# A change to a kernel

A Trainium2 kernel in Tile. Each change is traced through the code before it is run; then its result is given, and at the end why.

## The inputs

From the reference program:

~~~python
D_MODEL = 1024
BATCH = 1
SEQ = 512
DEPTH = 2
N_MIXERS = 2
N_GLA_LAYERS = (DEPTH + 1) // 2
N_ATTN_LAYERS = DEPTH // 2
GRID_W = 64
GLA_HEADS = 4
GLA_KEY_DIM = D_MODEL // 2
GLA_VAL_DIM = D_MODEL
GLA_DK = GLA_KEY_DIM // GLA_HEADS
GLA_DV = GLA_VAL_DIM // GLA_HEADS
GLA_GATE_RANK = 16
GLA_GATE_NORMALIZER = 16.0
GLA_CHUNK = 64
GLA_IN_DIM = 2 * GLA_KEY_DIM + 2 * GLA_VAL_DIM + 2 * GLA_GATE_RANK
ATTN_HEAD_DIM = 128
ATTN_Q_HEADS = D_MODEL // ATTN_HEAD_DIM
ATTN_KV_HEADS = 2
ATTN_GROUP = ATTN_Q_HEADS // ATTN_KV_HEADS
ATTN_QKV_DIM = (ATTN_Q_HEADS + 2 * ATTN_KV_HEADS) * ATTN_HEAD_DIM
QUERY_BLOCK = 128
ROPE_THETA = 10000.0
ROPE_PAIRS_PER_AXIS = ATTN_HEAD_DIM // 4
D_FF = 2816
CONV_WIDTH = 3
NORM_EPS = 1e-6
kernel_name = 'hybrid_gla_gqa2drope_convffn_encoder'
_drawn_inputs = setup_inputs
def setup_inputs(seed: int = 0) -> dict:
    key = jax.random.key(seed)
    ks = jax.random.split(key, 20)
    nrm = lambda k, shape, s: jax.random.normal(k, shape, jnp.float32) * s
    NG, NA = N_GLA_LAYERS, N_ATTN_LAYERS
    return {
        'x': nrm(ks[0], (BATCH, SEQ, D_MODEL), 1.0),
        'norm_mix': 1.0 + nrm(ks[1], (DEPTH, D_MODEL), 0.01),
        'norm_ffn': 1.0 + nrm(ks[2], (DEPTH, D_MODEL), 0.01),
        'gla_w_in': nrm(ks[3], (NG, D_MODEL, GLA_IN_DIM), D_MODEL ** -0.5),
        'gla_w_gate_up_f': nrm(ks[4], (NG, GLA_GATE_RANK, GLA_KEY_DIM), GLA_GATE_RANK ** -0.5),
        'gla_b_gate_f': nrm(ks[5], (NG, GLA_KEY_DIM), 0.1),
        'gla_w_gate_up_b': nrm(ks[6], (NG, GLA_GATE_RANK, GLA_KEY_DIM), GLA_GATE_RANK ** -0.5),
        'gla_b_gate_b': nrm(ks[7], (NG, GLA_KEY_DIM), 0.1),
        'gla_norm': 1.0 + nrm(ks[8], (NG, GLA_DV), 0.01),
        'gla_w_out': nrm(ks[9], (NG, GLA_VAL_DIM, D_MODEL), GLA_VAL_DIM ** -0.5),
        'attn_w_qkv': nrm(ks[10], (NA, D_MODEL, ATTN_QKV_DIM), D_MODEL ** -0.5),
        'attn_q_norm': 1.0 + nrm(ks[11], (NA, ATTN_HEAD_DIM), 0.01),
        'attn_k_norm': 1.0 + nrm(ks[12], (NA, ATTN_HEAD_DIM), 0.01),
        'attn_w_out': nrm(ks[13], (NA, ATTN_Q_HEADS * ATTN_HEAD_DIM, D_MODEL),
                          (ATTN_Q_HEADS * ATTN_HEAD_DIM) ** -0.5),
        'ffn_w_up': nrm(ks[14], (DEPTH, D_MODEL, 2 * D_FF), D_MODEL ** -0.5),
        'ffn_w_conv': nrm(ks[15], (DEPTH, CONV_WIDTH, 2 * D_FF), CONV_WIDTH ** -0.5),
        'ffn_b_conv': nrm(ks[16], (DEPTH, 2 * D_FF), 0.01),
        'ffn_w_down': nrm(ks[17], (DEPTH, D_FF, D_MODEL), D_FF ** -0.5),
    }
def setup_inputs(seed=0):
    import zlib
    import numpy as np
    out = dict(_drawn_inputs(seed))
    spreads = {}
    factors = {'norm_mix': 4.313,
     'norm_ffn': 5.795,
     'gla_b_gate_f': 2.853,
     'gla_b_gate_b': 2.903,
     'gla_norm': 8.0,
     'attn_q_norm': 38.552,
     'attn_k_norm': 45.035,
     'ffn_b_conv': 16.48}
    for name, (base, spread) in spreads.items():
        noise = np.random.default_rng([zlib.crc32(name.encode()), seed]).standard_normal(out[name].shape)
        drawn = base * np.exp(spread * noise) if base else spread * noise
        out[name] = __import__('jax').numpy.asarray(drawn.astype(out[name].dtype))
    for name, factor in factors.items():
        out[name] = (out[name] * factor).astype(out[name].dtype)
    return out
~~~

## The kernel

This version passes the check below. Parts that the changes do not touch are left out, as marked.

~~~python
import collections
from contextlib import ExitStack
import concourse.bass as bass
from concourse import mybir
from concourse._compat import with_exitstack
from concourse.masks import make_identity, make_lower_triangular
F32 = mybir.dt.float32
F32R = mybir.dt.float32r
U8 = mybir.dt.uint8
AF = mybir.ActivationFunctionType
ALU = mybir.AluOpType
P = 128
S = 512
D = 1024
KC = D // P
NT = S // P
EPS = 1e-6
GH, DK, DV = 4, 128, 256
CHUNK = 64
QH, HD = 8, 128
DFF = 2816
FC = DFF // P
SEG_BANKS = (("acc", "acc", "pt", "pt"), ("s", "s", "acc", "acc"), ("acc", "pt", "pt", "s"), ("s", "acc", "acc", "acc"))
GATE_STEPS, GATE_LAG = (1, 3, 5, 7, 10, 12, 15, 17), 2
LAGS = (5, 6)
Q_STEPS = {1: (0, (4,) * 4), 2: (4, (3, 3, 2, 2, 2, 2, 2)), 3: (11, (2,) * 8)}
Q_READY = {1: (4, (3, 3, 2, 1, 1, 0, 1)), 2: (11, (3, 2, 2, 1, 1, 1, 0, 1)), 3: (19, (3, 2, 2, 1, 1, 1, 0, 1))}
O_STEPS = (20, 22, 24, 27, 30, 33, 34, 34, 35, 35, 36, 37)
NQ, NPART = 4, 2
PLAIN = ([(c, k) for c in range(4) for k in range(16, 20)] + [(c, k) for c in range(4) for k in (20, 21)]
         + [(c, k) for c in range(4, 8) for k in range(16, 22)])
DOWN_AFTER = {9: 0, 17: 1}
SEVEN = (4, 6, 12, 14, 18, 20)
PC_NORM = 0
PC_BG = PC_NORM + 32
PC_QK = PC_BG + 8
PC_GN = PC_QK + 4
PC_N = PC_GN + 2
@with_exitstack
def hybrid_encoder_kernel(
    ctx: ExitStack,
    tc,
    xT: bass.AP,
    par: bass.AP,
    conv: bass.AP,
    w_gate: bass.AP,
    rope: bass.AP,
    scan_mask: bass.AP,
    w_vg: bass.AP,
    w_r: bass.AP,
    w_kq: bass.AP,
# ... lines 52 to 58 left out
):
    nc = tc.nc
    pe, act, dve, pool, sync = nc.tensor, nc.scalar, nc.vector, nc.gpsimd, nc.sync
    mm = pe.matmul
    cp = ctx.enter_context(tc.tile_pool(name="cp", bufs=1))
    sp = ctx.enter_context(tc.tile_pool(name="sp", bufs=1))
    pp = ctx.enter_context(tc.tile_pool(name="pp", bufs=1, space=bass.MemoryType.PSUM))
    uid = [0]
    def nm(s):
        uid[0] += 1
        return f"{s}{uid[0]}"
    PS = {"acc": 3, "s": 2, "pt": 2, "po": 1}
    def bank(tag, n):
        return pp.tile([P, S], F32, tag=tag, bufs=PS[tag], name=nm(n))
    def pair(tag, bufs, dt, n):
        return sp.tile([P, 2 * S], dt, tag=tag, bufs=bufs, name=nm(n))
    def big(dt, n):
        return pair("g", 22, dt, n)
    def tmp(tag, n, w=S):
        return sp.tile([P, w], F32, tag=tag, bufs={"u": 4, "t": 6, "sq": 3}[tag], name=nm(n))
    def tiny(w, n, tag="tiny"):
        return sp.tile([P, 8], F32, tag=tag, bufs={"tiny": 36, "tiny2": 4}[tag], name=nm(n))[:, :w]
    x = [cp.tile([P, S], F32, name=f"x{c}") for c in range(KC)]
    prm = cp.tile([P, PC_N], F32, name="prm")
    class Weights:
        def __init__(self):
            self.todo, self.made, self.raw, self.by_dma, self.pending = [], {}, {}, [], []
            self.sums, self.last, self.fine = {}, None, []
        def add(self, src, strips=None, pieces=2, by=None):
            for i in strips or range(src.shape[0]):
                self.todo += [(src, i, h) for h in range(pieces)]
                if pieces > 2:
                    self.sums[id(src), i] = by
        def make(self, key):
            src, i, h = key
            if h == 0 and (id(src), i) not in self.raw:
                t = sp.tile([P, 4 * S], F32, tag="raw", bufs=2, name=nm("raw"))
                n = 4 if any(src is a and i < m for a, m in self.fine) else 1
                for q in range(n):
                    sl = slice(q * 4 * S // n, (q + 1) * 4 * S // n)
                    sync.dma_start(t[:, sl], src[i, :, sl])
                self.raw[id(src), i] = t
            if (id(src), i) in self.sums:
                self.made[id(src), i, h] = self.summed(self.raw[id(src), i], h, self.sums[id(src), i])
                return
            r = self.raw[id(src), i][:, h * 2 * S : (h + 1) * 2 * S]
            hi, lo = pair("wh", 3, F32R, "wh"), pair("wl", 3, F32R, "wl")
            if any(src is a and i < n for a, n in self.by_dma):
                act.activation(hi, r, AF.Copy)
                act.activation(lo, r, AF.Copy, scale=-1.0)
                self.pending.append((lo, r))
            else:
                self.split(hi, lo, r, 2 if src is w_vg and i < 2 else 1, src is w_vg and i == 0 and h == 0)
            self.made[id(src), i, h] = (hi, lo)
        def summed(self, raw, h, by):
            a21, a11, a12, a22 = (raw[:, n * S : (n + 1) * S] for n in range(4))
            if h == 0:
                r = tmp("t", "sum")
                with tc.issue_after(self.last.ins) if self.last else ExitStack():
                    by.tensor_tensor(r, a21, a11, ALU.add)
                    by.tensor_tensor(a21, a21, a22, ALU.add)
                hi, lo = pair("wh", 3, F32R, "wh"), pair("wl", 3, F32R, "wl")
                for sl, y in ((slice(0, S), r), (slice(S, 2 * S), a11)):
                    act.activation(hi[:, sl], y, AF.Copy)
                    dve.tensor_tensor(lo[:, sl], y, hi[:, sl].bitcast(F32), ALU.subtract)
                return hi, lo
            if h == 1:
                by.tensor_tensor(a11, a21, a11, ALU.add)
                r = raw[:, : 2 * S]
            elif h == 2:
                r = raw[:, 2 * S :]
            else:
                r = tmp("sq", "sum4")
                by.tensor_tensor(r, a11, a12, ALU.add)
                hi, lo = (sp.tile([P, S], F32R, tag="sq", bufs=3, name=nm(n)) for n in ("wh4", "wl4"))
                act.activation(hi, r, AF.Copy)
                self.last = dve.tensor_tensor(lo, r, hi.bitcast(F32), ALU.subtract)
                return hi, lo
            if h == 1:
                t = sp.tile([P, 4 * S], F32R, tag="ring", bufs=1, name=nm("ring"))
                hi, lo = t[:, : 2 * S], t[:, 2 * S :]
            else:
                hi, lo = pair("wh", 3, F32R, "wh"), pair("wl", 3, F32R, "wl")
            if h == 2:
                act.activation(hi, r, AF.Copy)
                act.activation(lo, r, AF.Copy, scale=-1.0)
                self.pending.append((lo, r))
            else:
                act.activation(hi, r, AF.Copy)
                dve.tensor_tensor(lo, r, hi.bitcast(F32), ALU.subtract)
            return hi, lo
        def flush(self):
            for lo, r in self.pending:
                pool.dma_start(lo.bitcast(F32), r, accum_op=ALU.add)
            self.pending = []
        def split(self, hi, lo, r, pieces, first):
            n = 2 * S // pieces
            for q in range(pieces):
                sl = slice(q * n, (q + 1) * n)
                if first and q == 0:
                    dve.tensor_copy(hi[:, sl], r[:, sl])
                else:
                    act.activation(hi[:, sl], r[:, sl], AF.Copy)
                dve.tensor_tensor(lo[:, sl], r[:, sl], hi[:, sl].bitcast(F32), ALU.subtract)
        def half(self, src, n, ahead=1):
            return self.piece(src, n // 2, n % 2, ahead)
        def piece(self, src, i, h, ahead):
            key = (id(src), i, h)
            self.flush()
            while key not in self.made:
                self.make(self.todo.pop(0))
            self.ahead(ahead - len(self.made) + 1)
            return self.made.pop(key)
        def ahead(self, n):
            while self.todo and n > 0:
                self.make(self.todo.pop(0))
                n -= 1
    W = Weights()
    up = [w_up[i] for i in range(2)]
    down_w = [w_down[i] for i in range(2)]
    def add_up(layer, chunks):
        for m in chunks:
            W.add(up[layer], (m,), 4 if m in SEVEN else 2, pool)
    def add_ffn(layer):
        first = 0
        for m, part in DOWN_AFTER.items():
            add_up(layer, range(first, m + 1))
            W.add(down_w[layer], range(part * NQ, (part + 1) * NQ), 4, dve)
            at = len(W.todo) - 4 * NQ - 1
            W.todo[at : at + 2] = W.todo[at + 1], W.todo[at]
            first = m + 1
        add_up(layer, range(first, FC))
        W.add(down_w[layer], range(NPART * NQ, down_w[layer].shape[0]))
    for a in (w_vg, w_kq, w_gout):
        W.add(a)
    add_ffn(0)
    qk_order = [w_akq[i : i + 1] for i in range(w_akq.shape[0])]
    for a in qk_order[:2] + [w_av] + qk_order[2:] + [w_aout]:
        W.add(a)
    add_ffn(1)
    W.by_dma += [(a, 1) for a in qk_order + [w_av]] + [(w_aout, 2)]
    W.fine += [(a, 1) for a in qk_order[2:]] + [(w_aout, 4), (up[1], 2)]
    act.dma_start(prm, par)
    raw = [sp.tile([P, 4 * S], F32, tag="raw", bufs=2, name=f"first{i}") for i in range(2)]
    for c in range(KC):
        r = slice((c % 4) * S, (c % 4 + 1) * S)
        sync.dma_start(x[c], xT[c * P : (c + 1) * P, :])
        sync.dma_start(raw[c // 4][:, r], w_vg[c // 4, :, r])
        W.raw[id(w_vg), c // 4] = raw[c // 4]
    eye = tmp("u", "eye")[:, :P]
    make_identity(nc, eye)
    identr = cp.tile([P, P], F32R, name="ident")
    dve.tensor_copy(identr, eye)
    ident = identr.bitcast(F32)
    two = tmp("u", "two")
    dve.memset(two[:, :P], 2.0 ** -5)
    dve.memset(two[:, P : 2 * P], -(2.0 ** -6))
# ... lines 216 to 218 left out
    halfneg = cp.tile([P, 8], F32, name="halfneg")
    dve.tensor_copy(halfneg, warm[:, :8])
    ones = cp.tile([P, 1], F32, name="ones")
    dve.memset(ones, 1.0 / D)
    bd = cp.tile([P, 2], F32, name="bd")
    dve.memset(bd, 0.0)
    dve.memset(bd[0:64, 0:1], 1.0 / HD)
    dve.memset(bd[64:128, 1:2], 1.0 / HD)
    def rsqrt_eps(src, w, n, scale=None, tag="tiny"):
        t = tiny(w, n, tag)
        if scale is None:
            dve.tensor_scalar(t, src, EPS, None, ALU.add)
        else:
            dve.tensor_scalar(t, src, scale, EPS, ALU.mult, ALU.add)
        r = tiny(w, n, tag)
        pool.tensor_tensor(r, t, halfneg[:, :w], ALU.pow)
        return r
    def bcast_rows(cols):
        ps = bank("po", "bc")
        for j in range(NT):
            pe.transpose(ps[:, j * P : (j + 1) * P], cols[j], ident)
        return ps
    class Norm:
        def __init__(self, idx):
            self.idx = idx
            self.ss = None
            self.hl = [None] * KC
            self.done = 0
        def chunk(self, c, late=False):
            self.high(c)
            self.low(c)
            if not late:
                self.square(c)
        def weight(self, c):
            return prm[:, PC_NORM + self.idx * KC + c : PC_NORM + self.idx * KC + c + 1]
        def high(self, c):
            t = pair("xhl", 8, F32R, "xhl")
            act.activation(t[:, :S], x[c], AF.Copy, scale=self.weight(c))
            self.hl[c] = (t[:, :S], t[:, S:])
        def low(self, c):
            hi, lo = self.hl[c]
            dve.scalar_tensor_tensor(lo, x[c], self.weight(c), hi.bitcast(F32), ALU.mult, ALU.subtract)
        def square(self, c):
            q = tmp("sq", "sq")
            act.activation(q, x[c], AF.Square)
            if self.ss is None:
                self.ss = q
            else:
                dve.tensor_tensor(self.ss, self.ss, q, ALU.add)
            self.done += 1
        def tokens(self):
            assert self.done == KC
            ps = bank("po", "ms")
            for j in range(NT):
                mm(ps[:, j : j + 1], self.ss[:, j * P : (j + 1) * P], ones, start=True, stop=True)
            self.ms = ps[:, :NT]
            r = rsqrt_eps(self.ms, NT, "rtok")
            self.rtok = cp.tile([P, NT], F32, name=nm("rtok"))
            dve.tensor_copy(self.rtok, r)
        def rows(self):
            b = bcast_rows([self.rtok[:, j : j + 1].to_broadcast([P, P]) for j in range(NT)])
            self.R = sp.tile([P, S], F32, tag="R", bufs=1, name=nm("R"))
            dve.tensor_copy(self.R, b)
    def mm3(ps, wh, wl, mh, ml, start, stop):
        mm(ps, wh, mh, start=start, stop=False)
        mm(ps, wh, ml, start=False, stop=False)
        return mm(ps, wl, mh, start=False, stop=stop)
    def feature_steps(wh, wl, hl, ps):
        for k in range(KC):
            sl = slice(k * P, (k + 1) * P)
            last = mm3(ps, wh[:, sl], wl[:, sl], *hl[k], k == 0, k == KC - 1)
            if k == 2:
                W.flush()
            yield last
    def feature_tile(*a):
        for last in feature_steps(*a):
            pass
        return last
    def token_steps(src, i0, hl, ps, width, per_half):
        for hf in range(KC // per_half):
            wh, wl = W.half(src, i0 + hf)
            late = src is w_vg and i0 > 0 and hf == 0
            for kk in range(per_half):
                todo = [(kk, j, i) for j in range(NT - late) for i in range(3)]
                if late and kk == 1:
                    todo += [(k, NT - 1, i) for k in range(2) for i in range(3)]
                if src is w_vg and i0 + hf * per_half + kk < 2:
                    todo.sort(key=lambda a: a[2])
                for a, j, i in todo:
                    k, sl = hf * per_half + a, slice(a * width, (a + 1) * width)
                    mm(ps[j][:, :width], hl[k][i == 2][:, j * P : (j + 1) * P], (wl if i == 1 else wh)[:, sl],
                       start=k == 0 and i == 0, stop=k == KC - 1 and i == 2)
                if kk == 1:
                    W.flush()
                yield
    def token_tiles(*a):
        for _ in token_steps(*a):
            pass
    def out_steps(src, hl, nxt, late):
        pss, ws = {}, {}
        def part(ng, ks):
            if ng not in pss:
                pss[ng] = [bank("s" if ng % 2 else "acc", "op") for _ in range(2)]
            for k in ks:
                hf, kk = divmod(k, 4)
# ... lines 324 to 332 left out
        def end(ng):
            for n in range(2):
                c = ng * 2 + n
                dve.tensor_tensor(x[c], x[c], pss[ng][n], ALU.add)
                nxt.chunk(c)
# ... lines 338 to 345 left out
    def gla(norm, nxt):
# ... lines 347 to 354 left out
        g = [big(F32, "g") for _ in range(NT)]
        def seg(i, between=None):
            ps = [bank(tag, "vg") for tag in SEG_BANKS[i]]
            for n, _ in enumerate(token_steps(w_vg, i * 4, norm.hl, ps, S, 2)):
                if between is not None:
                    between(n)
            return ps
        def seg_out(ps, dst, h):
            for j in range(NT):
                o = dst[j][:, h * S : (h + 1) * S]
                r = norm.rtok[:, j : j + 1]
                dve.tensor_scalar(o, ps[j], r, None, ALU.mult)
# ... lines 367 to 372 left out
        smask = cp.tile([P, P], U8, name="smask")
# ... lines 374 to 376 left out
        cw = cp.tile([P, 2 * 2 * FC * 4], F32, name="cw")
        rraw = sp.tile([P, KC * 32], F32, tag="sq", bufs=3, name="rraw")
# ... lines 379 to 384 left out
        graw = sp.tile([P, 4 * S], F32, tag="raw", bufs=2, name="graw")
# ... lines 386 to 397 left out
        rst = sp.tile([P, S], F32R, tag="t", bufs=6, name="rst")
        act.activation(rst, rf, AF.Copy)
        dve.tensor_tensor(rst[32:64, :], rf[32:64, :], rst[32:64, :].bitcast(F32), ALU.subtract)
        EK, FK = {}, {}
# ... lines 402 to 437 left out
        def beside(n):
            for lag in (GATE_LAG, 0):
                if n - lag in GATE_STEPS:
                    next(gates[GATE_STEPS.index(n - lag)], None)
# ... lines 442 to 445 left out
        def kproj(h):
            kqt = big(F32, "kq")
            psk = bank("acc" if h else "pt", "k")
            for last in feature_steps(*W.half(w_kq, 2 * h), norm.hl, psk):
                yield last, kqt
            dve.tensor_tensor(kqt[:, S:], psk, norm.R, ALU.mult)
        def whole(steps):
            for res in steps:
                pass
            return res
        def qproj(h, kqt):
            psq = bank("acc" if h else "pt", "q")
            last = feature_tile(*W.half(w_kq, 2 * h + 1), norm.hl, psq)
            dve.scalar_tensor_tensor(kqt[:, :S], psq, DK ** -0.5, norm.R, ALU.mult, ALU.mult)
            return last
        ORDERS = ([0, 1, 2], [3, 2, 1])
        def f32r(tag, n):
            return sp.tile([P, S], F32R, tag=tag, bufs={"u": 4, "t": 6}[tag], name=nm(n))
        def keys(h, kqt):
            ends = big(F32, "end")
            ends = [ends[:, :S], ends[:, S:]]
            for d in range(2):
                e, f = EK[h, d], ends[d]
                on_dve = dve.tensor_tensor(e[:, S:], e[:, S:], kqt[:, S:], ALU.mult)
                sup = slice(0, 3) if d == 0 else slice(1, 4)
                v3 = lambda t: t.rearrange("p (s t) -> p s t", t=P)[:, sup, :]
                pool.tensor_tensor(v3(f), v3(e[:, S:]), FK[h, d][:, sup].rearrange("p (s o) -> p s o", o=1)
                                   .to_broadcast([P, 3, P]), ALU.mult)
            return ends, on_dve
        def factors(h, kqt):
            for d in range(2):
                e = EK[h, d]
                dve.tensor_tensor(e[:, :S], e[:, :S], kqt[:, :S], ALU.mult)
        def rows(h, ends, last):
            res = []
            for d, order in enumerate(ORDERS):
                kt = bank("pt", "kt")
                for i, s in enumerate(order):
                    with tc.issue_after(last.ins):
                        last = pe.transpose(kt[:, i * P : (i + 1) * P], ends[d][:, s * P : (s + 1) * P], ident)
                hi, lo = f32r("t", "kth")[:, : 3 * P], f32r("u", "ktl")[:, : 3 * P]
                act.activation(hi, kt[:, : 3 * P], AF.Copy)
                dve.tensor_tensor(lo, kt[:, : 3 * P], hi.bitcast(F32), ALU.subtract)
                res.append((hi, lo))
            return res, last
        def inner(h, last):
            banks = []
            for d in range(2):
                e = EK[h, d]
                b = bank("acc", "in")
                for s in range(NT):
                    o = s * P
                    with tc.issue_after(last.ins):
                        last = mm(b[:, o : o + P], e[:, S + o : S + o + P], e[:, o : o + P], start=True, stop=True)
                banks.append(b)
            return banks, last
        def masked(banks):
            at = tmp("t", "at")
            act.activation(at, banks[0], AF.Copy)
            at3 = at.rearrange("p (s c) -> p s c", c=P)
            msk = smask.rearrange("p (o c) -> p o c", o=1).to_broadcast([P, NT, P])
            dve.copy_predicated(at3, msk, banks[1].rearrange("p (s c) -> p s c", c=P))
            hi, lo = f32r("u", "ath"), f32r("u", "atl")
            act.activation(hi, at, AF.Copy)
            on_dve = dve.tensor_tensor(lo, at, hi.bitcast(F32), ALU.subtract)
            return hi, lo, on_dve
        def values(h):
            t = sp.tile([P, 4 * S], F32R, tag="ring", bufs=1, name=nm("vr"))
            for s in range(NT):
                r = v[s][:, h * DV : (h + 1) * DV]
                hi = t[:, s * DV : (s + 1) * DV]
                act.activation(hi, r, AF.Copy)
                dve.tensor_tensor(t[:, 2 * S + s * DV : 2 * S + (s + 1) * DV], r, hi.bitcast(F32), ALU.subtract)
            return [(t[:, s * DV : (s + 1) * DV], t[:, 2 * S + s * DV : 2 * S + (s + 1) * DV]) for s in range(NT)]
        def outer(h, kts, at, vs, last):
            st, og = {}, []
            for d, order in enumerate(ORDERS):
                kh, kl = kts[d]
                sa = tmp("t", "sa")
                sb = tmp("t", "sb") if d == 0 else st["b"]
                st["b"] = sb
                step = 1 if d == 0 else -1
                kv = bank("acc", "kv")
                kv2 = bank("acc" if d else "po", "kv2")
                place = [kv[:, :DV], kv[:, DV:], kv2[:, :DV]]
                slot = [sa[:, :DV], sa[:, DV:], sb[:, d * DV : (d + 1) * DV]]
                for i, s in enumerate(order):
                    sl = slice(i * P, (i + 1) * P)
                    with tc.issue_after(last.ins):
                        last = mm3(place[i], kh[:, sl], kl[:, sl], *vs[s], True, True)
                act.activation(slot[0], place[0], AF.Copy)
                for i in (1, 2):
                    on_dve = dve.scalar_tensor_tensor(slot[i], slot[i - 1], FK[h, d][:, order[i] : order[i] + 1],
                                                      place[i], ALU.mult, ALU.add)
                for i, s in enumerate(order):
                    st[d, s + step] = slot[i]
            for s in range(NT):
                if s % 2 == 0:
                    bo = bank("pt" if h == GH - 1 else "s", "o")
                og.append(bo[:, (s % 2) * DV : (s % 2 + 1) * DV])
                sl = slice(s * P, (s + 1) * P)
                for i, (l, r) in enumerate(((at[0], vs[s][0]), (at[0], vs[s][1]), (at[1], vs[s][0]))):
                    last = mm(og[s], l[:, sl], r, start=s % 2 == 0 and i == 0, stop=False, skip_group_check=True)
            return st, og, last, on_dve
        gr = {}
        def outputs(h, st, og, last):
            for s in reversed(range(NT)):
                parts = [(EK[h, d][:, s * P : (s + 1) * P], st[d, s]) for d in range(2) if (d, s) in st]
                for i, (l, r) in enumerate(parts):
                    with tc.issue_after(last.ins):
                        last = mm(og[s], l, r, start=False, stop=i == len(parts) - 1, skip_group_check=True)
            return last
        def gated(h, og, after=None):
            oss = tiny(4, "oss")
            for s in range(NT):
                junk = tmp("sq", "junk", DV)
                act.activation(junk, og[s], AF.Square, accum_out=oss[:, s : s + 1])
            ors = rsqrt_eps(oss, NT, "ors", 1.0 / DV)
            gr[h] = big(F32R, "gr")
            for s in range(NT):
                r = g[s][:, h * DV : (h + 1) * DV]
                with tc.issue_after(after.ins) if after else ExitStack():
                    dve.scalar_tensor_tensor(r, og[s], ors[:, s : s + 1], r, ALU.mult, ALU.mult)
                pool.dma_start(gr[h][:, s * DV : (s + 1) * DV].bitcast(F32), r)
        def tail(h, last=None):
            t3 = gr.pop(h)
            for c in range(2):
                tp = bank("pt", "tp")
                for s in range(NT):
                    with tc.issue_after(last.ins) if last else ExitStack():
# ... lines 576 to 579 left out
                act.activation(t[:, :S], tp, AF.Copy, scale=w)
                dve.scalar_tensor_tensor(t[:, S:], tp, w, t[:, :S].bitcast(F32), ALU.mult, ALU.subtract)
                oh[2 * h + c] = (t[:, :S], t[:, S:])
        _, kqt = whole(kproj(0))
# ... lines 584 to 586 left out
        last = qproj(0, kqt)
        for h in range(GH):
            factors(h, kqt)
            if h == 0:
                steps = kproj(1)
                for _ in range(3):
                    last, kqt = next(steps)
                banks, last = inner(h, last)
                kts, last = rows(h, ends, last)
# ... lines 596 to 619 left out
                    tail(h - 1, last)
                with tc.issue_after(last.ins):
                    last = qproj(h + 1, kqt)
        last = outputs(GH - 1, st, og, last)
        gated(GH - 1, og)
        osteps = out_steps(w_gout, oh, nxt, (range(6), (6, 7)))
        for i in range(12):
            if i == 4:
                tail(GH - 2)
            next(osteps)
        sync.dma_start(cw, conv)
        tail(GH - 1)
        for _ in osteps:
            pass
        return cw
    def ffn(layer, norm, cw, nxt):
        w_dn = down_w[layer]
        ahead = {(m + i // 2, i % 2): n for m in DOWN_AFTER for i, n in ((-1, 2), (0, 2), (1, 5))}
        ahead.update({(m - 1, t): 2 for m in SEVEN for t in range(2)})
        plain = {}
        down = []
        quads = {}
        inputs = []
        def plain_up(m):
            pss = []
            for t in range(2):
                ps = bank("s" if t else "acc", "up")
                feature_tile(*W.half(up[layer], 2 * m + t, ahead.get((m, t), 1)), norm.hl, ps)
                pss.append(ps)
                if t == 0 and m in DOWN_AFTER:
                    down.append(down_part(DOWN_AFTER[m]))
                    next(down[-1])
                if m == 0 and t == 0:
                    norm.tokens()
                elif m == 0:
                    norm.rows()
            for ps in pss:
                u = tmp("u", "u")
                dve.tensor_tensor(u, ps, norm.R, ALU.mult)
                yield u
        def product(pieces, src, strip, pairs, i, dst, start):
            h, o = PLACE[i]
            if h not in pieces:
                pieces[h] = W.piece(src, strip, h, 3)
            wh, wl = pieces[h]
            for j, p in enumerate(pairs):
                sl = slice(o + j * P, o + (j + 1) * P)
                mh, ml = p[i]
                for a, (w, m) in enumerate(((wh, mh), (wh, ml), (wl, mh))):
                    mm(dst, w[:, sl], m, start=start and j == 0 and a == 0, stop=j == len(pairs) - 1 and a == 2,
                       skip_group_check=True)
            W.flush()
        def seven_up(m):
            pieces = {}
            go = lambda *a: product(pieces, up[layer], m, inputs, *a)
            r1, r2 = (bank("acc", n)[:, :H] for n in ("r1", "r2"))
            go(1, r1, True)
            act.activation(r2, r1, AF.Copy)
            r4 = bank("pt", "r4")[:, :H]
            go(7, r4, True)
            go(6, r2, False)
            r3 = bank("s", "r3")[:, :H]
            act.activation(r3, r2, AF.Copy)
            go(2, r1, False)
            go(5, r2, False)
            c, d = tmp("u", "u"), tmp("u", "u")
            act.activation(d[:, H:], r2, AF.Copy)
            dve.tensor_tensor(c[:, :H], r1, norm.R[:, :H], ALU.mult)
            go(4, r3, False)
            dve.tensor_tensor(d[:, H:], d[:, H:], r4, ALU.add)
            go(3, r2, False)
            act.activation(d[:, :H], r3, AF.Copy)
            dve.tensor_tensor(d[:, :H], d[:, :H], r4, ALU.add)
            dve.tensor_tensor(c[:, H:], r2, norm.R[:, H:], ALU.mult)
            yield c
            dve.scalar_tensor_tensor(d, d, -1.0, norm.R, ALU.mult, ALU.mult)
            yield d
        def act_up(m):
            res = []
            for t, u in enumerate((seven_up if m in SEVEN else plain_up)(m)):
                cc = ((layer * 2 + t) * FC + m) * 4
                w = lambda i: cw[:, cc + i : cc + i + 1]
                y = tmp("t", "y")
                act.activation(y, u, AF.Identity, scale=w(1), bias=w(3))
                dve.scalar_tensor_tensor(y[:, 1:], u[:, : S - 1], w(0), y[:, 1:], ALU.mult, ALU.add)
                dve.scalar_tensor_tensor(y[:, : S - 1], u[:, 1:], w(2), y[:, : S - 1], ALU.mult, ALU.add)
                res.append(y)
            act.activation(res[1], res[1], AF.Silu)
            dve.tensor_tensor(res[0], res[0], res[1], ALU.mult)
            return res[0]
        H = S // 2
        def split(y, t, o=0, n=S):
            act.activation(t[:, o : o + n], y, AF.Copy)
            dve.tensor_tensor(t[:, S + o : S + o + n], y, t[:, o : o + n].bitcast(F32), ALU.subtract)
        def prepare(p, y1, y2):
            q = tmp("t", "q")
            b11, b12, b21, b22 = y1[:, :H], y1[:, H:], y2[:, :H], y2[:, H:]
            pool.tensor_tensor(q[:, :H], b22, b12, ALU.subtract)
            pool.tensor_tensor(b12, b11, b12, ALU.subtract)
            t = [big(F32R, "gu") for _ in range(3)]
            if p % 2 == 0:
                quads["half"] = big(F32R, "gu")
            t4 = quads["half"]
            split(y2, t[1])
            split(y1, t[0])
            dve.scalar_tensor_tensor(q[:, H:], b12, -1.0, b22, ALU.mult, ALU.subtract)
            split(q, t[2])
            dve.scalar_tensor_tensor(b21, q[:, H:], -1.0, b21, ALU.mult, ALU.subtract)
            o = (p % 2) * H
            split(b21, t4, o, H)
            half = lambda a, i: (a[:, i : i + H], a[:, S + i : S + i + H])
            quads[p] = {1: half(t[0], 0), 5: half(t[0], H), 2: half(t[1], 0), 3: half(t[1], H),
                        7: half(t[2], 0), 6: half(t[2], H), 4: half(t4, o)}
        def prepare_input(p):
            y1, y2, q = (tmp("t", n) for n in ("x1", "x2", "q"))
            for i, y in enumerate((y1, y2)):
                act.activation(y, x[2 * p + i], AF.Copy, scale=norm.weight(2 * p + i))
            b11, b12, b21, b22 = y1[:, :H], y1[:, H:], y2[:, :H], y2[:, H:]
            pool.tensor_tensor(q[:, :H], b22, b12, ALU.subtract)
            pool.tensor_tensor(b12, b11, b12, ALU.subtract)
            t = [big(F32R, "xt") for _ in range(2)]
            split(b12, t[0], 0, H)
            dve.scalar_tensor_tensor(q[:, H:], b12, -1.0, b22, ALU.mult, ALU.subtract)
            split(q, t[1])
            dve.scalar_tensor_tensor(b21, q[:, H:], -1.0, b21, ALU.mult, ALU.subtract)
            split(b21, t[0], H, H)
            half = lambda a, i: (a[:, i : i + H], a[:, S + i : S + i + H])
            whole = lambda k, i: tuple(a[:, i : i + H] for a in norm.hl[k])
            inputs.append({1: whole(2 * p, 0), 5: half(t[0], 0), 2: whole(2 * p + 1, 0), 3: whole(2 * p + 1, H),
                           7: half(t[1], 0), 6: half(t[1], H), 4: half(t[0], H)})
        PLACE = {1: (0, S), 7: (0, 0), 6: (1, S), 5: (1, 0), 2: (2, 0), 4: (2, S), 3: (3, 0)}
        def down_part(part):
            pairs = [quads.pop(part * NQ + i) for i in range(NQ)]
            st = [{} for _ in range(NQ)]
            pieces = [{} for _ in range(NQ)]
            go = lambda n, *a: product(pieces[n], w_dn, part * NQ + n, pairs, *a)
            def begin(n):
                r = st[n]
                r[1] = bank("acc", "r1")
                go(n, 1, r[1][:, :H], True)
                r[2] = bank("acc", "r2")
                act.activation(r[2][:, :H], r[1][:, :H], AF.Copy)
            begin(0)
            yield
            for n in range(NQ):
                r, c, d = st[n], x[2 * n], x[2 * n + 1]
                r1, r2 = r[1][:, :H], r[2][:, :H]
                go(n, 6, r2, False)
                r3 = bank("s", "r3")[:, :H]
                act.activation(r3, r2, AF.Copy)
                r4 = bank("pt", "r4")[:, :H]
                go(n, 7, r4, True)
                go(n, 2, r1, False)
                go(n, 5, r2, False)
                r5 = tmp("u", "r5", H)
                act.activation(r5, r2, AF.Copy)
                dve.tensor_tensor(c[:, :H], c[:, :H], r1, ALU.add)
                go(n, 4, r3, False)
                if n + 1 < NQ:
                    begin(n + 1)
                two = lambda a: a.rearrange("p (o t) -> p o t", t=H)
                dve.tensor_tensor(two(d), two(d), two(r4).to_broadcast([P, 2, H]), ALU.subtract)
                dve.tensor_tensor(d[:, H:], d[:, H:], r5, ALU.subtract)
                dve.tensor_tensor(d[:, :H], d[:, :H], r3, ALU.subtract)
                go(n, 3, r2, False)
                dve.tensor_tensor(c[:, H:], c[:, H:], r2, ALU.add)
        def end(c, ps):
            if nxt is not None or c < KC - 1:
                dve.tensor_tensor(x[c], x[c], ps, ALU.add)
                if nxt is not None:
                    nxt.chunk(c)
                else:
                    sync.dma_start(out[c * P : (c + 1) * P, :], x[c])
            else:
                for sl, queue in ((slice(0, S // 2), sync), (slice(S // 2, S), act)):
                    dve.tensor_tensor(x[c][:, sl], x[c][:, sl], ps[:, sl], ALU.add)
                    queue.dma_start(out[c * P : (c + 1) * P, sl], x[c][:, sl])
        held = []
        for m in range(FC):
            held.append(act_up(m))
            if m < KC // 2:
                prepare_input(m)
# ... lines 802 to 804 left out
            if m % 2 == 0:
                continue
            if m < 2 * NQ * NPART:
                prepare(m // 2, *held)
            else:
                for i, y in enumerate(held):
                    t = big(F32R, "gu")
                    split(y, t)
                    plain[m - 1 + i] = (t[:, :S], t[:, S:])
            held = []
        cur, open_ = None, {}
        for u, (c, k) in enumerate(PLAIN):
            if u % 8 == 0:
                cur = W.half(w_dn, NPART * NQ * 2 + u // 8)
            sl = slice((u % 8) * P, (u % 8 + 1) * P)
            if c not in open_:
                open_[c] = bank("s" if c == 3 else "acc", "dn")
            mm3(open_[c], cur[0][:, sl], cur[1][:, sl], *plain[k], k == 2 * NQ * NPART, k == FC - 1)
            if k == FC - 1:
                end(c, open_[c])
    def attention(norm, nxt):
# ... lines 826 to 829 left out
        eps = cp.tile([P, 2 * NT], F32, name="eps")
# ... lines 831 to 833 left out
        def scale_tok(sq, by, keep):
            ps = bank("acc", "hs")
            for j in range(NT):
                mm(ps[:, 2 * j : 2 * j + 2], sq[:, j * P : (j + 1) * P], bd, start=True, stop=True)
            t = tiny(8, "hs", "tiny2")
            dve.scalar_tensor_tensor(by_two(t), by_two(ps[:, :8]), by, by_block(eps[by]), ALU.mult, ALU.add)
            o = cp.tile([P, 8], F32, name=nm(keep))
            pool.tensor_tensor(o, t, halfneg, ALU.pow)
            return o
        def roped(i, wcol, by, keep, tag="acc"):
            pa, pb = bank(tag, "A"), bank(tag, "B")
            yield from feature_steps(*W.half(qk_order[i], 0), norm.hl, pa)
            yield from feature_steps(*W.half(qk_order[i], 1), norm.hl, pb)
            qa, qb = tmp("sq", "qa"), tmp("sq", "qb")
            act.activation(qa, pa, AF.Square)
            act.activation(qb, pb, AF.Square)
            dve.tensor_tensor(qa, qa, qb, ALU.add)
            yield
            wa, wb = prm[:, wcol : wcol + 1], prm[:, wcol + 1 : wcol + 2]
            t = [tmp("u", "rt") for _ in range(4)]
            rt = ((t[0], pa, wa, cos), (t[2], pa, wa, sin), (t[1], pb, wb, sin), (t[3], pb, wb, cos))
            def turned(n):
                dst, src, w, tab = rt[n]
                dve.scalar_tensor_tensor(dst, src, w, tab, ALU.mult, ALU.mult)
            turned(0)
            yield
            sc = scale_tok(qa, by, keep)
            yield
            turned(1)
            yield
            turned(2)
            yield
            yield
            turned(3)
            yield
            res = big(F32, "ry")
            res = [res[:, :S], res[:, S:]]
            sub = dve if tag == "s" or keep == "ksc" else pool
            def head(e):
                r = slice(64 * e, 64 * e + 64)
                sub.tensor_tensor(res[e][0:64, :], t[0][r, :], t[1][r, :], ALU.subtract)
                pool.tensor_tensor(res[e][64:128, :], t[2][r, :], t[3][r, :], ALU.add)
                return res[e]
            return head, sc
        def split(y, tile_):
            act.activation(tile_[:, :S], y, AF.Copy)
            dve.tensor_tensor(tile_[:, S:], y, tile_[:, :S].bitcast(F32), ALU.subtract)
        def whole(gen):
            while True:
                try:
                    next(gen)
                except StopIteration as e:
                    return e.value
# ... lines 887 to 899 left out
        heads = {}
        def qpair(i, tag="acc"):
            head, sc = yield from roped(1 + i, PC_QK, float(HD), "qsc", tag)
            for e in range(2):
                y = head(e)
                yield
                t = big(F32R, "q")
                split(y, t)
                heads[2 * i + e] = (t, sc, e)
                yield
        def run(gen, n):
            for _ in range(n):
                next(gen)
# ... lines 913 to 954 left out
        def shares(h, j, after):
            p, sm, rc = probs[h, j]
            with tc.issue_after(after.ins):
                dve.reciprocal(rc, sm)
            dve.tensor_scalar(p, p, rc, None, ALU.mult)
            probs[h, j] = p
        ring = sp.tile([P, 4 * S], F32R, tag="ring", bufs=1, name=nm("ring"))
        def copy(h, j):
            n = (h * NT + j) % 6
            if n < 4:
                t = ring[:, n * S : (n + 1) * S]
            else:
                t = sp.tile([P, S], F32R, tag="tR"[n - 4], bufs=(6, 1)[n - 4], name=nm("pr"))
            act.dma_start(t.bitcast(F32), probs[h, j])
            probs[h, j] = t
# ... lines 970 to 984 left out
        def mix(h, k):
            if k == 0:
                pos[h] = bank("po", "po")
            vo = k * 256 + (h // 4) * HD
            ph, pl = pts[h][k // 2]
            mm3(pos[h], vh[:, vo : vo + HD], vl[:, vo : vo + HD], ph[:, k % 2, :], pl[:, k % 2, :], k == 0, k == NT - 1)
            if k == NT - 1:
                t = big(F32R, "oT") if h < 4 else pair("xhl", 8, F32R, "oT")
                split(pos[h], t)
                oh[h] = (t[:, :S], t[:, S:])
# ... lines 995 to 1027 left out
def _layout(inputs):
# ... lines 1029 to 1048 left out
    col = np.tile(np.arange(64, dtype=np.float32), 8)
# ... lines 1050 to 1062 left out
    def outw(m):
        return con(ks(m).reshape(KC, P, 4, 2, P).transpose(2, 1, 0, 3, 4).reshape(4, P, 4 * S))
    a["w_gout"] = outw(i["gla_w_out"][0])
    w = i["attn_w_qkv"][0]
    def halves(m):
        n = m.shape[1] // 256
        t = m.reshape(KC, P, n, 2, 2, 64)
        return t.transpose(2, 1, 4, 0, 3, 5).reshape(n, P, 4 * S)
# ... lines 1071 to 1073 left out
    up = i["ffn_w_up"].reshape(2, KC, P, 2, FC, P)
# ... lines 1075 to 1080 left out
    for part in range(NPART):
# ... lines 1082 to 1089 left out
def kernel(**inputs):
# ... lines 1091 to 1097 left out
    for name, a in _layout(inputs).items():
        arrays[f"in_{name}_dram"] = a
        args[name] = nc.dram_tensor(f"in_{name}_dram", a.shape, _mybir.dt.from_np(a.dtype), kind="ExternalInput").ap()
    args["out"] = nc.dram_tensor("out_0_dram", (D, S), _mybir.dt.from_np(_np.dtype("float32")), kind="ExternalOutput").ap()
# ... lines 1102 to 1106 left out
~~~

## The check

Each version is built for the chip and then run in the instruction-level simulator with its race detector on. The run must end, and the outputs must be finite and agree with the reference within bounds. A version can fail by a data race, a semaphore race, a deadlock, NaN or inf, wrong values, a read of memory that it has not written, or a refusal by the build. The simulator fills memory that was never written with NaN and refuses most reads of bytes that still belong to an earlier tile. Tile gives a tile its slot at its first write; tiles of one tag take their slots in the order in which the code first writes them, while other ready work may be reordered; a deadlock over slots is found when the kernel is built.

## Change 1, to the kernel above

~~~diff
--- before.py
+++ after.py
@@ -30,7 +30,7 @@
 PLAIN = ([(c, k) for c in range(4) for k in range(16, 20)] + [(c, k) for c in range(4) for k in (20, 21)]
          + [(c, k) for c in range(4, 8) for k in range(16, 22)])
 DOWN_AFTER = {9: 0, 17: 1}
-SEVEN = (4, 6, 12, 14, 18, 20)
+SEVEN = (5, 12, 18, 20)
 PC_NORM = 0
 PC_BG = PC_NORM + 32
 PC_QK = PC_BG + 8
@@ -83,12 +83,12 @@
     class Weights:
         def __init__(self):
             self.todo, self.made, self.raw, self.by_dma, self.pending = [], {}, {}, [], []
-            self.sums, self.last, self.fine = {}, None, []
-        def add(self, src, strips=None, pieces=2, by=None):
+            self.sums, self.last, self.fine = set(), None, []
+        def add(self, src, strips=None, pieces=2):
             for i in strips or range(src.shape[0]):
                 self.todo += [(src, i, h) for h in range(pieces)]
                 if pieces > 2:
-                    self.sums[id(src), i] = by
+                    self.sums.add((id(src), i))
         def make(self, key):
             src, i, h = key
             if h == 0 and (id(src), i) not in self.raw:
@@ -99,7 +99,7 @@
                     sync.dma_start(t[:, sl], src[i, :, sl])
                 self.raw[id(src), i] = t
             if (id(src), i) in self.sums:
-                self.made[id(src), i, h] = self.summed(self.raw[id(src), i], h, self.sums[id(src), i])
+                self.made[id(src), i, h] = self.summed(self.raw[id(src), i], h)
                 return
             r = self.raw[id(src), i][:, h * 2 * S : (h + 1) * 2 * S]
             hi, lo = pair("wh", 3, F32R, "wh"), pair("wl", 3, F32R, "wl")
@@ -110,26 +110,26 @@
             else:
                 self.split(hi, lo, r, 2 if src is w_vg and i < 2 else 1, src is w_vg and i == 0 and h == 0)
             self.made[id(src), i, h] = (hi, lo)
-        def summed(self, raw, h, by):
+        def summed(self, raw, h):
             a21, a11, a12, a22 = (raw[:, n * S : (n + 1) * S] for n in range(4))
             if h == 0:
                 r = tmp("t", "sum")
                 with tc.issue_after(self.last.ins) if self.last else ExitStack():
-                    by.tensor_tensor(r, a21, a11, ALU.add)
-                    by.tensor_tensor(a21, a21, a22, ALU.add)
+                    dve.tensor_tensor(r, a21, a11, ALU.add)
+                    dve.tensor_tensor(a21, a21, a22, ALU.add)
                 hi, lo = pair("wh", 3, F32R, "wh"), pair("wl", 3, F32R, "wl")
                 for sl, y in ((slice(0, S), r), (slice(S, 2 * S), a11)):
                     act.activation(hi[:, sl], y, AF.Copy)
                     dve.tensor_tensor(lo[:, sl], y, hi[:, sl].bitcast(F32), ALU.subtract)
                 return hi, lo
             if h == 1:
-                by.tensor_tensor(a11, a21, a11, ALU.add)
+                dve.tensor_tensor(a11, a21, a11, ALU.add)
                 r = raw[:, : 2 * S]
             elif h == 2:
                 r = raw[:, 2 * S :]
             else:
                 r = tmp("sq", "sum4")
-                by.tensor_tensor(r, a11, a12, ALU.add)
+                dve.tensor_tensor(r, a11, a12, ALU.add)
                 hi, lo = (sp.tile([P, S], F32R, tag="sq", bufs=3, name=nm(n)) for n in ("wh4", "wl4"))
                 act.activation(hi, r, AF.Copy)
                 self.last = dve.tensor_tensor(lo, r, hi.bitcast(F32), ALU.subtract)
@@ -178,12 +178,14 @@
     down_w = [w_down[i] for i in range(2)]
     def add_up(layer, chunks):
         for m in chunks:
-            W.add(up[layer], (m,), 4 if m in SEVEN else 2, pool)
+            W.add(up[layer], (m,), 4 if m in SEVEN else 2)
+            if m in SEVEN:
+                W.todo[-5:-3] = W.todo[-4], W.todo[-5]
     def add_ffn(layer):
         first = 0
         for m, part in DOWN_AFTER.items():
             add_up(layer, range(first, m + 1))
-            W.add(down_w[layer], range(part * NQ, (part + 1) * NQ), 4, dve)
+            W.add(down_w[layer], range(part * NQ, (part + 1) * NQ), 4)
             at = len(W.todo) - 4 * NQ - 1
             W.todo[at : at + 2] = W.todo[at + 1], W.todo[at]
             first = m + 1
@@ -635,17 +637,21 @@
     def ffn(layer, norm, cw, nxt):
         w_dn = down_w[layer]
         ahead = {(m + i // 2, i % 2): n for m in DOWN_AFTER for i, n in ((-1, 2), (0, 2), (1, 5))}
-        ahead.update({(m - 1, t): 2 for m in SEVEN for t in range(2)})
+        ahead.update({(m - 1 + i // 2, i % 2): n for m in SEVEN for i, n in ((-1, 2), (0, 2), (1, 5))})
         plain = {}
         down = []
         quads = {}
         inputs = []
+        begun = []
         def plain_up(m):
             pss = []
             for t in range(2):
                 ps = bank("s" if t else "acc", "up")
                 feature_tile(*W.half(up[layer], 2 * m + t, ahead.get((m, t), 1)), norm.hl, ps)
                 pss.append(ps)
+                if t == 0 and m + 1 in SEVEN:
+                    begun.append(seven_up(m + 1))
+                    next(begun[-1])
                 if t == 0 and m in DOWN_AFTER:
                     down.append(down_part(DOWN_AFTER[m]))
                     next(down[-1])
@@ -672,31 +678,36 @@
         def seven_up(m):
             pieces = {}
             go = lambda *a: product(pieces, up[layer], m, inputs, *a)
-            r1, r2 = (bank("acc", n)[:, :H] for n in ("r1", "r2"))
+            r1 = bank("acc", "r1")[:, :H]
             go(1, r1, True)
+            r2 = bank("acc", "r2")[:, :H]
             act.activation(r2, r1, AF.Copy)
-            r4 = bank("pt", "r4")[:, :H]
-            go(7, r4, True)
+            yield
             go(6, r2, False)
             r3 = bank("s", "r3")[:, :H]
             act.activation(r3, r2, AF.Copy)
+            r4 = bank("pt", "r4")[:, :H]
+            go(7, r4, True)
             go(2, r1, False)
+            c, d = tmp("u", "u"), tmp("u", "u")
+            dve.tensor_tensor(c[:, :H], r1, norm.R[:, :H], ALU.mult)
             go(5, r2, False)
-            c, d = tmp("u", "u"), tmp("u", "u")
-            act.activation(d[:, H:], r2, AF.Copy)
-            dve.tensor_tensor(c[:, :H], r1, norm.R[:, :H], ALU.mult)
             go(4, r3, False)
-            dve.tensor_tensor(d[:, H:], d[:, H:], r4, ALU.add)
-            go(3, r2, False)
-            act.activation(d[:, :H], r3, AF.Copy)
-            dve.tensor_tensor(d[:, :H], d[:, :H], r4, ALU.add)
-            dve.tensor_tensor(c[:, H:], r2, norm.R[:, H:], ALU.mult)
+            r5 = bank("pt", "r5")[:, :H]
+            go(3, r5, True)
+            act.activation(d[:, :H], r4, AF.Copy)
+            act.activation(d[:, H:], r4, AF.Copy)
+            dve.tensor_tensor(d[:, H:], d[:, H:], r2, ALU.add)
+            dve.tensor_tensor(d[:, :H], d[:, :H], r3, ALU.add)
+            act.activation(c[:, H:], r5, AF.Copy)
+            dve.tensor_tensor(c[:, H:], c[:, H:], r2, ALU.add)
+            dve.tensor_tensor(c[:, H:], c[:, H:], norm.R[:, H:], ALU.mult)
             yield c
             dve.scalar_tensor_tensor(d, d, -1.0, norm.R, ALU.mult, ALU.mult)
             yield d
         def act_up(m):
             res = []
-            for t, u in enumerate((seven_up if m in SEVEN else plain_up)(m)):
+            for t, u in enumerate(begun.pop() if m in SEVEN else plain_up(m)):
                 cc = ((layer * 2 + t) * FC + m) * 4
                 w = lambda i: cw[:, cc + i : cc + i + 1]
                 y = tmp("t", "y")
@@ -714,8 +725,8 @@
         def prepare(p, y1, y2):
             q = tmp("t", "q")
             b11, b12, b21, b22 = y1[:, :H], y1[:, H:], y2[:, :H], y2[:, H:]
-            pool.tensor_tensor(q[:, :H], b22, b12, ALU.subtract)
-            pool.tensor_tensor(b12, b11, b12, ALU.subtract)
+            dve.tensor_tensor(q[:, :H], b22, b12, ALU.subtract)
+            dve.tensor_tensor(b12, b11, b12, ALU.subtract)
             t = [big(F32R, "gu") for _ in range(3)]
             if p % 2 == 0:
                 quads["half"] = big(F32R, "gu")
@@ -735,8 +746,8 @@
             for i, y in enumerate((y1, y2)):
                 act.activation(y, x[2 * p + i], AF.Copy, scale=norm.weight(2 * p + i))
             b11, b12, b21, b22 = y1[:, :H], y1[:, H:], y2[:, :H], y2[:, H:]
-            pool.tensor_tensor(q[:, :H], b22, b12, ALU.subtract)
-            pool.tensor_tensor(b12, b11, b12, ALU.subtract)
+            dve.tensor_tensor(q[:, :H], b22, b12, ALU.subtract)
+            dve.tensor_tensor(b12, b11, b12, ALU.subtract)
             t = [big(F32R, "xt") for _ in range(2)]
             split(b12, t[0], 0, H)
             dve.scalar_tensor_tensor(q[:, H:], b12, -1.0, b22, ALU.mult, ALU.subtract)
~~~

### Trace

1. Hunks in order.
   - `SEVEN` becomes `(5, 12, 18, 20)`.
   - `Weights.sums` becomes a set, and `add`, `make` and `summed` lose `by`. All sums go to the vector engine.
   - `add_up` swaps two `W.todo` entries after each seven-product strip.
   - `add_ffn` drops the `dve` argument.
   - `ahead` gets new keys around m - 1.
   - `begun` is new. `plain_up` starts `seven_up(m + 1)` at t == 0, ahead of the `DOWN_AFTER` branch.
   - `seven_up` yields early, allocates r2 later, and takes a second "pt" bank r5.
   - `act_up` uses `begun.pop()`.
   - `prepare` and `prepare_input` move two subtracts each to the vector engine.

2. The sums. `dve.tensor_tensor(r, a21, a11, ALU.add)` reads two SBUF slices, both starting at partition 0, so the Trainium skill's rule about two SBUF inputs in different quadrants is met. The in-place write of a21 follows the read of a21 for `r`, in code order on one engine, and Tile tracks it. The membership test `(id(src), i) in self.sums` matches `self.sums.add((id(src), i))`. Nothing fails here.

3. Algebra of `seven_up`. Old: c[:H] = M1+M2, c[H:] = M1+M6+M5+M3, d[:H] = M1+M6+M4+M7, d[H:] = M1+M6+M5+M7. New:
   - r2 = M1, then +6, copied to r3, then +5.
   - r3 gets +4.
   - r4 = M7 and r5 = M3.
   - d[H:] = r4 + r2, d[:H] = r4 + r3.
   - c[H:] = r5 + r2, then times R. c[:H] = r1 (M1+M2) times R.

   All four agree. Each vector add has one PSUM input only, as in `dve.tensor_tensor(c[:, H:], c[:, H:], r2, ALU.add)`.

4. Written bits. r2 and r3 are seeded by `act.activation` and then accumulated with start False. By the Trainium skill's PSUM page, engine writes leave the bits alone, so columns 0..255 must already carry set bits from an earlier matmul in that bank. Before m = 4 the "acc" and "s" banks hold `feature_tile` outputs of 512 columns, and later half-bank products set the same 256 columns. r5 uses `go(3, r5, True)`, whose first matmul starts the group. Values stand.

5. Generator pairing. For m = 4, 11, 17, 19 the test `m + 1 in SEVEN` holds, and each of these is plain, so `begun.append(seven_up(m + 1))` runs once per member. The next m pops it. After the first `next`, the remaining yields are c and d, matching `enumerate` t = 0, 1. `inputs` is complete by m = 4 because `prepare_input` runs for m = 0..3.

6. The queue order, first trip m = 5. `add_up(layer, range(0, 10))` has appended (4,0), (4,1), then (5,0), (5,1), (5,2), (5,3). `W.todo[-5:-3] = W.todo[-4], W.todo[-5]` gives (4,0), (5,0), (4,1), (5,1), … At plain_up(4), t = 0 consumes (4,0), `seven_up(5)` asks for (5,0), and t = 1 asks for (4,1). Request order equals queue order. Banks: "acc" holds ps, r1, r2, which is exactly three; t = 1 uses "s". No problem on this trip.

7. Middle trip m = 12, in `range(10, 18)`: entry -5 is (11,1), so the order is (11,0), (12,0), (11,1). This also matches. The same holds for m = 20 with (19,0), (20,0), (19,1).

8. The trip m = 18 is different: is entry -5 still (17,1)? `add_ffn` first appends strips 10..17, then `W.add(down_w[layer], range(part * NQ, (part + 1) * NQ), 4)`, sixteen pieces of four strips d0..d3. Its own swap, `at = len(W.todo) - 4 * NQ - 1`, gives (17,0), (d0,0), (17,1), (d0,1), … (d3,3). Only then does `add_up(layer, range(first, FC))` start with first = 18. After `W.add` of (18,0..3), entry -5 is (d3,3). The swap yields … (d3,2), (18,0), (d3,3), (18,1). So (18,0) sits behind (17,1) and fifteen down pieces.

9. Request order at m = 17, t = 0. The code runs
   `if t == 0 and m + 1 in SEVEN:` → `next(begun[-1])`
   before
   `if t == 0 and m in DOWN_AFTER:` → `next(down[-1])`.
   `go(1, r1, True)` calls `W.piece(up, 18, 0, 3)`, whose loop `while key not in self.made: self.make(self.todo.pop(0))` makes whatever of (d0,0), (17,1), (d0,1) … (d3,2) is not yet made, then (18,0). Python finishes this without an error, since `made` is only a dictionary. The question is whether the tiles have slots.

10. Slots. Pieces h = 0 and h = 2 each write a "wh" and a "wl" pair, `pair("wh", 3, F32R, "wh")`, three slots; h = 1 uses "ring" with one slot; h = 3 uses "sq". First writes on tag "wh" follow code order:
    - (17,1) and (d0,0), whichever is first
    - (d0,2)
    - (d1,0)
    - (d1,2) and so on to (d3,2)
    - (18,0)

    (17,1) can leave: its matmuls go to an "s" bank and other ready work may move ahead. (d0,0), (d0,2), (d1,0) then fill all three slots, and (d1,2) needs a release. Separately, "ring" for (d1,1) needs (d0,1) released.

11. Can (d0,0) be released? On tag "acc" the first-write order in the code is ps of m = 17, r1 of strip 18, r2 of strip 18, then the down r1. The down r1 may not be first written before r1 of strip 18. That one is first written by the matmul reading (18,0), whose "wh" slot stands behind (d1,2) in step 10.

12. The circle: the (18,0) weights wait on a "wh" slot; that slot waits on the readers of (d0,0); the first of those readers write the down r1, which waits its turn behind r1 of strip 18; r1 of strip 18 waits on the (18,0) weights. Reordering of ready work does not help, because nothing on the circle is ready. Freeing ps of m = 17 adds an "acc" slot but does not change the tag order. The left-out lines 802 to 804 come after `act_up(m)`, thus later in the code, and cannot move these first writes.

13. Remaining places. `prepare` and `prepare_input` on the vector engine keep the same operands, SBUF inputs and tracked in-place writes, with no new memory. "pt" now holds r4 and r5, its two slots; both are read before `yield c`. `norm.R` is written by `norm.rows()` at m = 0, before any `seven_up`. None of these fails.

14. Weighing. The values, bits and operands hold, while the circle in steps 8 to 12 is certain on every schedule, in layer 0 already, and is met while the kernel is built. The forecast is a deadlock over slots, caused by strip 18's first piece being asked for ahead of the down strips that precede it in `W.todo`.

Verdict before the run: it deadlocks (chance of passing: 3 in 100).

### Result

The version deadlocked.

~~~text
DeadlockException: Deadlock detected!
Tile gu761_4694 (needed by I-4695, InstActivation from kernel.py::723) is waiting for a slot of tag 'g' of pool 'sp' (bufs=22); all of that tag's slots are held by gu584_3458, gu585_3459, gu586_3460, gu587_3461, gu620_3658, gu621_3659, gu622_3660, gu640_3841, gu641_3842, gu642_3843, gu643_3844, gu667_4006, gu668_4007, gu669_4008, xt376_2096, xt377_2097, xt392_2187, xt393_2188, xt413_2295, xt414_2296, xt433_2397, xt434_2398.
Tile wh700_4163 (needed by I-4165, InstActivation from kernel.py::143) is waiting for a slot of tag 'wh' of pool 'sp' (bufs=3); all of that tag's slots are held by wh679_4060, wh690_4138, wh697_4153.
Tile wl701_4164 (needed by I-4166, InstActivation from kernel.py::144) is waiting for a slot of tag 'wl' of pool 'sp' (bufs=3); all of that tag's slots are held by wl680_4061, wl691_4139, wl698_4154.
Tile ring699_4160 (needed by I-4161, InstActivation from kernel.py::147) is waiting for a slot of tag 'ring' of pool 'sp' (bufs=1); all of that tag's slots are held by ring689_4135.
Tile raw715_4198 (needed by I-4199, InstDMACopy from kernel.py::99) is waiting for a slot of tag 'raw' of pool 'sp' (bufs=2); all of that tag's slots are held by raw695_4148, raw705_4173.
Tile wh4703_4169 (needed by I-4171, InstActivation from kernel.py::134) is waiting for a slot of tag 'sq' of pool 'sp' (bufs=3); all of that tag's slots are held by sum4702_4167, wh4693_4144, wl4694_4145.
If the tiles on a line above must be live at the same time, raise bufs= for their tag or give some of them another tag.
  line 1113, in kernel: with _tile.TileContext(nc) as tc:
~~~

## Trying a fix

Steps 8 to 12 found it: wh679 is (d0,0), wh690 is (d0,2), wh697 is (d1,0), and waiting wh700 and ring699 are (d1,2) and (d1,1). Strip 18 must begin after `down_part(1)`: queuing (18,0) earlier would pin raw and "acc" slots. Strips 5, 12 and 20 keep their early start.

~~~diff
--- before.py
+++ after.py
@@ -180,5 +180,5 @@
         for m in chunks:
             W.add(up[layer], (m,), 4 if m in SEVEN else 2)
-            if m in SEVEN:
+            if m in SEVEN and m - 1 not in DOWN_AFTER:
                 W.todo[-5:-3] = W.todo[-4], W.todo[-5]
     def add_ffn(layer):
@@ -650,5 +650,5 @@
                 feature_tile(*W.half(up[layer], 2 * m + t, ahead.get((m, t), 1)), norm.hl, ps)
                 pss.append(ps)
-                if t == 0 and m + 1 in SEVEN:
+                if t == 0 and m + 1 in SEVEN and m not in DOWN_AFTER:
                     begun.append(seven_up(m + 1))
                     next(begun[-1])
@@ -708,4 +708,7 @@
         def act_up(m):
             res = []
+            if m in SEVEN and m - 1 in DOWN_AFTER:
+                begun.append(seven_up(m))
+                next(begun[-1])
             for t, u in enumerate(begun.pop() if m in SEVEN else plain_up(m)):
                 cc = ((layer * 2 + t) * FC + m) * 4
~~~

The queue again runs (17,0), (d0,0), (17,1), (d0,1) to (d3,3), (18,0), and requests follow it, provided the left-out lines 802 to 804 likely finish the down part before m = 18. The extra `next` keeps two yields for `enumerate`. The remaining early starts need three "acc" banks and two raw tiles, exactly what exists. A second slot circle around strips 19 and 20, or a value fault not yet run, is the main risk. Chance of passing: 82 in 100.

The patched version passed the check.

The run confirms that the fault lay in strip 18's start inside m = 17; the patched version was not run on a chip. The patch cures the fault: queue and requests agree again. It gives up the early start of strip 18 only. The three hunks ran together, so none is proven alone. The forecast guessed at lines 802 to 804: they are not printed, so that the down part is finished there, before strip 18, is inferred and not shown. No other member of `SEVEN` follows a key of `DOWN_AFTER`.

## Why change 1 failed

The rule is the check's own: tiles of one tag are first written in the order in which the code writes them. The message adds that a tile waits while all of its tag's slots are held. An early request that makes more pieces than their tags have slots is therefore safe only if readers of the earlier pieces can run and free slots.

In the first kernel strip 18 began at its own turn, after the down pieces, so its request matched `W.todo`.

On a chip. The build stops while the instructions are being ordered, so no program exists and nothing reaches a chip.

The trace in hindsight. Steps 8 to 12 decided it. Of these, 8, 9 and 10 hold as recounted: fifteen down pieces precede (18,0), and the "wh" slots fill as step 10 said. The message settles step 10's open point: (17,1) did leave, for no held "wh" tile is numbered like it. The "acc" link of steps 11 and 12 fits the printed code, but the message names no "acc" tile. The patched version passes with strip 18 begun after the down pieces, as those steps imply. No deciding step rested on left-out lines.

To carry over. When a work queue is reordered by fixed offsets from its end, check for every member which entry really stands at that offset. Where a generator starts early, check that the readers of what it pops off the queue can run and free slots.
